# A change to a kernel

A Trainium2 kernel in raw Bass. Each change is traced through the code before it is run; then its result is given, and at the end why.

## The inputs

From the reference program:

~~~python
D_MODEL = 1024
BATCH = 1
SEQ = 256
DEPTH = 1
CHUNK = 64
Q_BLOCK = 128
RMS_EPS = 1e-6
ROPE_THETA = 10000.0
MAX_STREAM_OFFSET_CHUNKS = 512
DA_HEADS = 8
DA_HEAD_DIM = 64
DA_QK_WIDTH = DA_HEADS * 2 * DA_HEAD_DIM
DA_V_DIM = 2 * DA_HEAD_DIM
DA_V_WIDTH = DA_HEADS * DA_V_DIM
MLA_HEADS = 8
MLA_Q_RANK = 384
MLA_KV_RANK = 256
MLA_NOPE_DIM = 128
MLA_ROPE_DIM = 64
MLA_V_DIM = 128
MLA_QK_DIM = MLA_NOPE_DIM + MLA_ROPE_DIM
MLA_V_WIDTH = MLA_HEADS * MLA_V_DIM
IN_SPLITS = (DA_QK_WIDTH, DA_QK_WIDTH, DA_V_WIDTH, MLA_Q_RANK, MLA_KV_RANK, MLA_ROPE_DIM,
             D_MODEL, D_MODEL)
IN_COLS = sum(IN_SPLITS)
D_FF = ((8 * D_MODEL // 3 + 255) // 256) * 256
RET_HEADS = 8
RET_QK_DIM = 64
RET_V_DIM = 128
DSA_HEADS = 8
DSA_HEAD_DIM = 64
DSA_KV_LATENT = 128
IDX_HEADS = 8
IDX_DIM = 64
IDX_TOPK = 256
N_BUCKETS = 32
MAX_DISTANCE = 128
N_GROUPS = 4
EXPERTS_PER_GROUP = 4
N_EXPERTS = N_GROUPS * EXPERTS_PER_GROUP
EXPERT_FF = 256
EXPERT_TOPK = 2
MOE_BLOCK = 4096
def setup_inputs(seed=0):
    out = dict(first_inputs(seed))
    for name, value in second_inputs(seed + 1).items():
        if name != "x":
            out[name + "_2"] = value
    return out
def setup_inputs(seed=0):
    import zlib
    import numpy as np
    out = dict(_drawn_inputs(seed))
    spreads = {}
    factors = {'q_a_norm': 6.802,
     'kv_a_norm': 4.676,
     'b_ada_2': 8.0,
     'norm_mix_g_2': 5.597,
     'ret_gn_g_2': 8.0,
     'dsa_kv_norm_g_2': 8.0,
     'rel_bias_2': 6.849,
     'b_gate_2': 8.0,
     'norm_ffn_g_2': 5.275,
     'b_group_router_2': 8.0,
     'b_expert_router_2': 8.0}
    for name, (base, spread) in spreads.items():
        noise = np.random.default_rng([zlib.crc32(name.encode()), seed]).standard_normal(out[name].shape)
        drawn = base * np.exp(spread * noise) if base else spread * noise
        out[name] = __import__('jax').numpy.asarray(drawn.astype(out[name].dtype))
    for name, factor in factors.items():
        out[name] = (out[name] * factor).astype(out[name].dtype)
    return out
~~~

## The kernel

This version passes the check below. Parts that the changes do not touch are left out, as marked.

~~~python
from contextlib import ExitStack
import numpy as np
import concourse.bass as bass
from concourse import mybir
F32 = mybir.dt.float32
F32R = mybir.dt.float32r
I32 = mybir.dt.int32
ALU = mybir.AluOpType
ACT = mybir.ActivationFunctionType
AX = mybir.AxisListType
P = 128
D = 1024
S = 256
NT = S // P
DK = D // P
CHUNK = 64
HEADS = 8
W = 512
UK = 2
UW = UK * W
NSLOT = 4
LEAD = 3
# ... lines 23 to 28 left out
QR, KVR, ROPE, NOPE = 384, 256, 64, 128
MLA_QK = NOPE + ROPE
C_W = QR + KVR + ROPE
QKV_W = 3 * D
DFF = 2816
EW = 256
N_FFN = DFF // EW
N_EXP = 16
# ... lines 37 to 63 left out
def shape_constants():
# ... lines 65 to 74 left out
    half = np.arange(32, dtype=np.float32)
# ... lines 76 to 91 left out
    one_hot = (bucket[None, :] == np.arange(BUCKETS)[:, None]).astype(np.float32)
    return c, one_hot
# ... lines 94 to 100 stand in the diff
    order += [(f"jn{n}", DK, "act") for n in range(9)]
    order += [(f"gt{n}", DK, "dve") for n in range(4)]
    order += [("ro0", DK, "dve"), ("ro1", DK, "dve"), ("do0", DK // 2, "dve"), ("do1", DK // 2, "dve")]
    order += [("xo0", DK, "dve"), ("xo1", DK, "dve")]
    order += [("MOE", 6 * N_EXP, None)]
    blocks, number, unit, count = {}, 0, 0, {"act": 0, "dve": 0}
    names = []
    for name, nk, engine in order:
# ... lines 109 to 112 left out
        units = -(-nk // UK)
# ... lines 114 to 119 left out
def plan_turns():
    order = [(f"x1.{g}", "dve") for g in range(4)]
# ... lines 122 to 163 left out
    turns, count, names = {}, {"act": 0, "dve": 0}, []
# ... lines 165 to 169 left out
BLOCKS, BLOCK_NAMES, N_UNITS = plan_blocks()
TURNS, TURN_NAMES = plan_turns()
class Counted:
    def __init__(self, engine, done):
        self.engine, self.done, self.n, self.shift = engine, done, 0, 0
# ... lines 175 to 182 left out
def two_blocks(nc, ins, consts, one_hot_d, small_d, lambda_d, router_d, rel_rows, out):
    ctx = ExitStack()
    with ctx:
# ... lines 186 to 195 left out
        a_hi = sb("a_hi", [P, DK, S], F32R)
        a_lo = sb("a_lo", [P, DK, S], F32R)
# ... lines 198 to 221 left out
        lin = psum("lin", [P, 4, W])
# ... lines 223 to 231 left out
        xn, _ = carve(0, NT, D)
# ... lines 233 to 237 left out
        kvb = [qkv[:, t, 0:2 * D] for t in range(NT)]
# ... lines 239 to 241 left out
        gate1 = mod[:, 2 * D:6 * D].rearrange("p (t n) -> p t n", t=NT)
        zz, bt1 = carve(0, NT, IN2_W)
        rt_t, bt2 = carve(bt1, 4, 2 * S)
        gate2, bt3 = carve(bt2, NT, 2 * D)
# ... lines 246 to 284 left out
        used = sem("units_used")
        evac = {"act": sem("blocks_evacuated_by_act"), "dve": sem("blocks_evacuated_by_dve")}
        turned = sem("turn_bank_filled")
        freed = {"act": sem("turn_bank_freed_by_act"), "dve": sem("turn_bank_freed_by_dve")}
# ... lines 289 to 300 left out
        merged = sem("merged_rows_ready")
# ... lines 302 to 314 left out
        xn_ready = sem("normalised_rows_ready")
# ... lines 316 to 340 left out
        first_rows = sem("sums_of_first_token_block")
# ... lines 342 to 373 left out
        def _(sp):
# ... lines 375 to 412 left out
            def load_mlp(name, n, moe):
# ... lines 414 to 416 left out
                pairs = (n - 3) // 2
# ... lines 418 to 476 left out
        def _(pool):
# ... lines 478 to 498 left out
            def norm_job(name):
                number, at, width, eps, n, n_act, n_dve, tokens = jobs[name]
                source = stat[:, at:at + tokens]
                if name.startswith("ret"):
                    pool.wait_ge(var_dve, n_dve)
                    source = stat[:, at + 1:at + 4:2]
                else:
                    pool.wait_ge(sq_act, n_act)
                    if n > tokens:
                        step(pool.tensor_tensor(st("ms", 2, 1), stat[:, at:at + 1], stat[:, at + 1:at + 2], ALU.add))
                        source = st("ms", 2, 1)
# ... lines 510 to 580 left out
        def _(act):
            split_at = [0]
            unit_at = [0]
            sq_at = [0]
            def split(u, shift=0, looped=False):
                s = u % NSLOT
                act.wait_ge(landed[s], 16 * (u // NSLOT + 1) + shift * 4)
                if u >= NSLOT or looped:
                    act.wait_ge(used, u - NSLOT + 1 + shift)
                act.activation(w_hi[:, s, :], raw[:, s, :], ACT.Copy).then_inc(hi_ready, 1)
            def split_to(n):
                while split_at[0] < min(n, N_UNITS):
                    split(split_at[0])
                    split_at[0] += 1
            def fill(n, until=None):
                end = unit_at[0] + n if until is None else BLOCKS[until][1] + BLOCKS[until][2]
                while unit_at[0] < end:
                    split_to(unit_at[0] + LEAD + 1)
                    unit_at[0] += 1
                    for name in BLOCK_NAMES:
                        if BLOCKS[name][1] + BLOCKS[name][2] == unit_at[0]:
                            if BLOCKS[name][3] == "act":
                                evacuate(name)
                            elif name[:2] == "gt":
                                gate_tanh(name)
            def evacuate(name):
# ... lines 607 to 613 stand in the diff
                        i = act.activation(gate1[:, t, c:c + W], lin[:, bank + t, :], ACT.Tanh,
                                           scale=st("half_r", t, 1))
# ... lines 616 to 621 stand in the diff
                        w = LOADS[name][2]
                        i = act.activation(zz[:, t, n * W:n * W + w], lin[:, bank + t, 0:w], ACT.Copy)
                i.then_inc(evac["act"], 1)
            def gate_tanh(name):
                n = int(name[2:])
                act.wait_ge(evac["dve"], BLOCKS[name][4])
                g = gate2[:, :, n * W:(n + 1) * W]
                act.activation(g, g, ACT.Tanh, scale=0.5).then_inc(tanh_ready, 1)
            def block_loop(first, pairs, target, scale=lambda t: 1.0, start=None):
                number, u0, units, _, _ = BLOCKS[first]
                assert u0 + LEAD <= split_at[0] <= u0 + 4 and unit_at[0] == u0
                def pair(i, looped):
                    for j in range(2):
                        for k in range(4):
                            u = u0 + LEAD + 4 * j + k
                            if looped or u >= split_at[0]:
                                split(u, i * 8, looped)
                            if start is not None and not looped:
                                start(4 * j + k)
                        act.wait_ge(used, i * 8 + (u0 + 4 * j + 4))
                        act.nop()
                        bank = 2 * ((number + j) % 2)
                        for t in range(NT):
                            e = act.activation(target[:, t, bass.ds(i * (2 * W) + j * W, W)],
                                               lin[:, bank + t, :], ACT.Copy, scale=scale(t))
                        e.then_inc(evac["act"], 1)
                pair(0, False)
                with act.Fori(1, pairs) as i:
                    pair(i, True)
                split_at[0] = u0 + LEAD + 8 * pairs
                unit_at[0] += 8 * pairs
            def bank_of(name):
                return turn[:, TURNS[name][0] % 2, :]
            def turned_hi(name, hi, k0, nk, scale=1.0):
# ... lines 656 to 666 stand in the diff
                for dst, src, scale in targets:
                    i = act.activation(dst, src, ACT.Copy, scale=scale)
                i.then_inc(freed["act"], 1)
            def squares(name, sources):
                for a, src in enumerate(sources):
# ... lines 672 to 675 left out
                    act.activation(act_junk[:, 0:n], src, ACT.Square, accum_out=ss(name, a)).then_inc(sq_act, 1)
            def exps(n, comps):
# ... lines 678 to 680 left out
                for j in range(comps):
                    for t in range(NT):
# ... lines 683 to 685 left out
                        if comps == 2:
                            src = sco[:, j, c]
                        elif n < 2 * HEADS:
                            src = sco[:, n % 2, c]
                        else:
                            src = dst
# ... lines 692 to 751 left out
            scale = MLA_QK ** -0.5
# ... lines 753 to 758 left out
            for i in range(HEADS + 2):
# ... lines 760 to 763 left out
                fill(MLA_FILL[i])
                if 1 <= i <= HEADS:
# ... lines 766 to 779 stand in the diff
            rows_hi("x2", 0)
            split_to(u_next + 4)
            squares("wo.1", [lin[:, b + 1, :] for b in banks])
            unit_at[0] = u_next
# ... lines 784 to 786 left out
            def silu_step(scale, u_end, shift=0):
                act.wait_ge(used, u_end + shift)
                for t in range(NT):
                    act.activation(act_s[:, t, :], lin[:, t, 0:EW], ACT.Silu, scale=scale(t)).then_inc(silud, 1)
            def mlp(name, label, n, scale=lambda t: 1.0):
                u = BLOCKS[name][1]
                turn0 = TURNS[f"{label}0"][0]
                assert split_at[0] in (u + LEAD, u + 4)
                split_to(u + 6)
                silu_step(scale, u + 4)
                split_to(u + 4 + LEAD)
                u += 4
                def one(e, u, last=False, shift=0, shift_e=0):
                    act.wait_ge(turned, turn0 + e + 1 + shift_e)
                    act.activation(b_hi[:, 0:2, :], turn[:, 0, :].rearrange("p (k n) -> p k n", k=2), ACT.Copy)\
                        .then_inc(turn_hi, 1)
                    for j in range(1 if last else 6):
                        if j == 3:
                            silu_step(scale, u + 4, shift)
                        if u + LEAD + j < N_UNITS:
                            split(u + LEAD + j, shift)
                one(0, u)
                u += 6
                pairs = (n - 3) // 2
                with act.Fori(0, pairs) as i:
                    for j in range(2):
                        one(1 + j, u + 6 * j, False, i * 12, i * 2)
                u += 12 * pairs
                for e in range(1 + 2 * pairs, n):
                    one(e, u, e == n - 1)
                    u += 2 if e == n - 1 else 6
                split_at[0] = min(u + LEAD - 1, N_UNITS)
# ... lines 819 to 825 stand in the diff
            squares("ffn.1", y_bank[1])
            act.wait_ge(x_ready, NT + 1)
            squares("u.0", [x[:, 0, :]])
            split_to(u_next + LEAD)
# ... lines 830 to 836 left out
            act.wait_ge(evac["act"], BLOCKS["jn7"][4])
# ... lines 838 to 841 left out
            for t in range(NT):
                act.activation(gate2[:, t, 0:D], zz[:, t, RG:RG + D], ACT.Tanh, scale=0.5).then_inc(tanh_ready, 1)
# ... lines 844 to 876 left out
            for i in range(HEADS + 2):
# ... lines 878 to 880 left out
                if 1 <= i <= HEADS:
# ... lines 882 to 890 stand in the diff
            act.wait_ge(x_ready, 2 * NT + 1)
            squares("v.0", [x[:, 0, :]])
            split_to(u_next + LEAD)
            rows_hi("v", 0)
# ... lines 895 to 900 left out
            act.activation(mix[0:20, 0:S], sco[0:20, 0, 0:S], ACT.Copy).then_inc(routed_out, 1)
# ... lines 902 to 910 left out
        def _(dve):
            split_at = [0]
            unit_at = [0]
# ... lines 914 to 919 left out
            def split_to(n):
                while split_at[0] < min(n, N_UNITS):
                    split(split_at[0])
                    split_at[0] += 1
            def fill(n, until=None):
                end = unit_at[0] + n if until is None else BLOCKS[until][1] + BLOCKS[until][2]
                while unit_at[0] < end:
                    split_to(unit_at[0] + LEAD + 1)
                    unit_at[0] += 1
                    for name in BLOCK_NAMES:
                        if BLOCKS[name][1] + BLOCKS[name][2] == unit_at[0] and BLOCKS[name][3] == "dve":
                            evacuate(name)
            def evacuate(name):
                number, u0, units, _, _ = BLOCKS[name]
                dve.wait_ge(used, u0 + units)
                bank = 2 * (number % 2)
                kind = name.rstrip("0123456789")
# ... lines 937 to 947 stand in the diff
                        i = dve.tensor_tensor(gate2[:, t, c], lin[:, bank + t, :], bias, ALU.add)
                    i.then_inc(done, 1)
                elif kind in ("pa", "ro"):
                    gate = gate1 if kind == "pa" else gate2
                    if kind == "ro":
                        dve.wait_ge(tanh_ready, NT + 4)
                    for t in range(NT):
                        i = dve.scalar_tensor_tensor(out=gate[:, t, c], in0=gate[:, t, c], scalar=1.0,
                                                     in1=lin[:, bank + t, :], op0=ALU.add, op1=ALU.mult)
# ... lines 957 to 975 stand in the diff
                dve.wait_ge(freed["act"], TURNS["ad5"][2])
                step(dve.tensor_tensor(tmp[:, 0, :], lin[:, bank + t, :], mod[:, 2 * D + n * W:2 * D + (n + 1) * W],
# ... lines 978 to 981 left out
                else:
                    i.then_inc(done, 1)
            def ada_part(g0, i, k):
# ... lines 985 to 987 left out
                dve.wait_ge(ada_in[k % n_s], i * (16 * DK // n_s) + (before + 16 * (k // n_s + 1)))
                if k:
                    dve.wait_ge(ada_done, i * DK + (g0 * DK + k))
                acc = mod[:, bass.ds(i * D + g0 * D, D)]
                dve.scalar_tensor_tensor(out=acc, in0=slots[k % n_s], scalar=c_col[:, k:k + 1], in1=acc,
                                         op0=ALU.mult, op1=ALU.add).then_inc(ada_done, 1)
            def block_loop(first, pairs, beside=None, start=None):
                u0 = BLOCKS[first][1]
                assert u0 + LEAD <= split_at[0] <= u0 + 4 and unit_at[0] == u0
                for k in range(8):
                    if u0 + LEAD + k >= split_at[0]:
                        split(u0 + LEAD + k)
                    if start is not None:
                        start(k)
                with dve.Fori(1, pairs) as i:
                    for k in range(8):
                        split(u0 + LEAD + k, i * 8)
                        if beside is not None:
                            beside(i - 1, k)
                split_at[0] = u0 + LEAD + 8 * pairs
                unit_at[0] += 8 * pairs
            def bank_of(name):
                return turn[:, TURNS[name][0] % 2, :]
            turn_pairs = [0]
            def turned_lo(name, hi, lo, k0, nk, scale=None):
                turn_pairs[0] += 1
                dve.wait_ge(turn_hi, turn_pairs[0])
                src = bank_of(name)[:, 0:nk * S].rearrange("p (k n) -> p k n", k=nk)
                up = hi[:, k0:k0 + nk, :].bitcast(F32)
                if scale is None:
                    i = dve.tensor_tensor(lo[:, k0:k0 + nk, :], src, up, ALU.subtract)
                else:
                    flat = "p k n -> p (k n)"
                    i = dve.scalar_tensor_tensor(out=lo[:, k0:k0 + nk, :].rearrange(flat), in0=src.rearrange(flat),
# ... lines 1022 to 1034 stand in the diff
                rotate(dve, step, tmp, v, trig[:, 0, t, :], trig[:, 1, t, :], trig[:, 2, t, :], groups)
            def row_maxima(n, comps):
# ... lines 1037 to 1047 left out
            def head_scaled(name, n, dst, width):
# ... lines 1049 to 1054 left out
                i.then_inc(freed["dve"], 1)
# ... lines 1056 to 1090 left out
            half, two, whole = mix[:, 0:64], mix[:, 64:128], mix[:, 0:128]
# ... lines 1092 to 1149 left out
            for i in range(HEADS + 2):
# ... lines 1151 to 1172 left out
                if i >= 2:
# ... lines 1174 to 1180 left out
                    j.then_inc(freed["dve"], 1)
                fill(DA_FILL[i][2])
                if i in (6, 7):
                    t = i - 6
                    dve.wait_ge(evac["act"], BLOCKS["uq2"][4])
                    v = qb[:, t, :].rearrange("p (h n) -> p h n", h=HEADS)[:, :, NOPE:MLA_QK]
                    rotate1(v.rearrange("p h (a n) -> p h a n", a=2), t, HEADS)
                    if t == 1:
                        dve.nop().then_inc(roped, 1)
            for g in range(4):
                turned_lo(f"oa.{g}", a_hi, a_lo, 2 * g, 2)
            for i in range(HEADS + 2):
# ... lines 1193 to 1196 left out
                    head_scaled(f"mo{i - 2}", HEADS + i - 2, lambda t: head_out[:, t, i - 2, :], P)
                if i < HEADS:
# ... lines 1199 to 1207 stand in the diff
            dve.wait_ge(rows_in[1], 16)
            dve.wait_ge(rows_in[2], 32)
            banks = [2 * (BLOCKS[f"wo{n}"][0] % 2) for n in range(2)]
            def wo_rows(t):
                weighted(t, [lin[:, b + t, :] for b in banks], rows[:, 1, :], "wo")
# ... lines 1213 to 1219 stand in the diff
            split_to(u_next + 4)
            dve.wait_ge(used, u_next)
            wo_rows(1)
            rows_lo("x2", 1)
            dve.wait_ge(xn_ready, 2 * NT)
            unit_at[0] = u_next
            for counted in (evac["dve"], evac["dve"], rows_used, rows_used):
                dve.nop().then_inc(counted, 1)
            def hidden(e, gate):
                dve.wait_ge(silud, 2 * e)
                for t in range(NT):
                    i = dve.scalar_tensor_tensor(out=hid[:, t, :], in0=act_s[:, t, :], scalar=gate(t),
                                                 in1=lin[:, t, EW:2 * EW], op0=ALU.mult, op1=ALU.mult)
                i.then_inc(hid_ready, 1)
            def mlp(name, n, e0, gated, beside=None, late=None):
                u = BLOCKS[name][1]
                pairs0 = turn_pairs[0]
                def gate_of(e):
                    if not gated:
                        return lambda t: rstd("x2", t)
                    if isinstance(e, int):
# ... lines 1241 to 1248 stand in the diff
                    dve.wait_ge(turn_hi, pairs0 + e + 1 + shift_e)
                    dve.tensor_tensor(b_lo[:, 0:2, :], turn[:, 0, :].rearrange("p (k n) -> p k n", k=2),
                                      b_hi[:, 0:2, :].bitcast(F32), ALU.subtract).then_inc(freed["dve"], 1)
# ... lines 1252 to 1262 left out
                pairs = (n - 3) // 2
# ... lines 1264 to 1276 left out
            wait_norm("x2")
            def gain_u():
                dve.wait_ge(freed["act"], TURNS["ad3"][2])
                dve.wait_ge(pool_rows_in[0], 16)
# ... lines 1281 to 1287 stand in the diff
            dve.wait_ge(x_ready, NT + 1)
            step(gained(0, mod[:, D:2 * D]))
            dve.wait_ge(used, u_next)
# ... lines 1291 to 1299 left out
            for counted in (rows_used, rows_used):
                dve.nop().then_inc(counted, 1)
# ... lines 1302 to 1385 left out
            for i in range(HEADS + 2):
                fill(DSA_FILL[i])
                if i < HEADS:
# ... lines 1389 to 1393 left out
                    dve.scalar_tensor_tensor(out=probs[:, h, 0, :], in0=sco[:, h, 0:SC_W], scalar=64 ** -0.5,
                                             in1=probs[:, h, 1, :], op0=ALU.mult, op1=ALU.add).then_inc(copied, 1)
# ... lines 1396 to 1399 left out
                                lambda t: zz[:, t, DQ + 64 * (i - 2):DQ + 64 * (i - 1)], 64)
                if i < HEADS:
# ... lines 1402 to 1410 stand in the diff
                                          in1=rows[:, 0, :], op0=ALU.add, op1=ALU.mult))
            fill(0, "xo0")
# ... lines 1413 to 1419 stand in the diff
                    rows_lo("v", 0)
                    split_to(u_next + 4)
                    dve.wait_ge(used, u_next)
# ... lines 1423 to 1427 left out
            dve.nop().then_inc(evac["dve"], 1)
# ... lines 1429 to 1466 left out
            dve.tensor_tensor(route_y, v2, v1, ALU.subtract).then_inc(route_in, 1)
# ... lines 1468 to 1477 left out
            step.mark(dve.tensor_tensor(per(r_em, 16), per(r_em, 16), over(route_y, 16), ALU.mult))
            step.wait()
# ... lines 1480 to 1486 stand in the diff
                weighted(t, y_bank[t], mod[:, 5 * D:6 * D])
                step.wait()
                dve.tensor_tensor(x[:, t, :], x[:, t, :], xn[:, t, :], ALU.add).then_inc(x_ready, 1)
            dve.wait_ge(x_ready, 4 * NT)
            dve.wait_ge(rows_in[1], 32)
            for t in range(NT):
                wait_norm(f"fin.{t}")
                dve.scalar_tensor_tensor(out=xn[:, t, :], in0=x[:, t, :], scalar=rstd("fin", t), in1=rows[:, 1, :],
                                         op0=ALU.mult, op1=ALU.mult).then_inc(xn_ready, 1)
        @block.tensor
        def _(pe):
            turn_at = [0]
            unit_at = [0]
# ... lines 1500 to 1503 left out
            def bank_free(name):
                number = BLOCKS[name][0]
                if number >= 2:
                    before = BLOCKS[BLOCK_NAMES[number - 2]]
                    pe.wait_ge(evac[before[3]], before[4])
            def left(name):
                kind = name.rstrip("0123456789")
# ... lines 1511 to 1513 left out
            def product_unit(name, part, shift=0, first=None, tokens=(0, 1)):
                number, u0, units, _, _ = BLOCKS[name]
# ... lines 1516 to 1523 left out
                for k in range(min(UK, nk_all - part * UK)):
                    kt = part * UK + k
                    start, stop = kt == 0, kt == nk_all - 1
                    for t in tokens:
                        c = slice(t * P, (t + 1) * P)
                        i = three(lin[:, 2 * (number % 2) + t, 0:width], hi[:, k0 + kt, c], lo[:, k0 + kt, c],
                                  wh[:, k, 0:width], wl[:, k, 0:width], start, stop)
# ... lines 1531 to 1547 stand in the diff
                    for name in BLOCK_NAMES:
                        _, u0, units, _, _ = BLOCKS[name]
                        if u0 <= unit_at[0] < u0 + units:
                            if unit_at[0] == u0:
# ... lines 1552 to 1562 stand in the diff
                    for j in range(2):
# ... lines 1564 to 1570 stand in the diff
                turn_at[0] += 1
                if number >= 2:
                    _, engine, count = TURNS[TURN_NAMES[number - 2]]
                    pe.wait_ge(freed[engine], count)
                return turn[:, number % 2, :]
            def turn_all(name, sources):
                b = turn_bank(name)
                at = 0
                for src in sources:
                    n, m = src.shape[-1], src.shape[0]
                    i = pe.transpose(b[0:n, at:at + m], src, ident[0:m, 0:m])
                    at += m
                i.then_inc(turned, 1)
            def turn_rows(label, source, n_k=DK):
# ... lines 1585 to 1596 stand in the diff
            def col(v, k, n=P):
                return v[:, k * n:(k + 1) * n]
            def scores(bank, q, k):
# ... lines 1600 to 1608 left out
            def ada_sums(n0, n1):
                pe.wait_ge(ada_done, DK * ((n1 + 1) // 2))
                for n in range(n0, n1):
# ... lines 1612 to 1621 stand in the diff
            def turn_qk(h):
                turn_all(f"qk{h}", [qkv[:, t, c + h * P:c + (h + 1) * P] for c in (0, D) for t in range(NT)])
# ... lines 1624 to 1627 left out
            for i in range(HEADS + 2):
# ... lines 1629 to 1631 left out
                if i < HEADS:
                    pe.wait_ge(freed["act"], TURNS[f"qk{i}"][2])
# ... lines 1634 to 1645 left out
                if i >= 2:
                    h = i - 2
                    pe.wait_ge(freed["act"], TURNS[f"dap{h}"][2])
                    weigh(f"dao{h}", probs_t[:, h % 2, :], [va[t][:, h * P:(h + 1) * P] for t in range(NT)], P)
                fill(DA_FILL[i][2])
            ada_sums(0, 4)
# ... lines 1652 to 1658 stand in the diff
            turn_all("kr", [lat[:, t, QR + KVR:C_W] for t in range(NT)])
            pairs_freed("oa.3")
# ... lines 1661 to 1665 left out
            for i in range(HEADS + 2):
                if i + 2 < HEADS:
                    turn_mq(i + 2)
                if i < HEADS:
                    n = HEADS + i
                    pe.wait_ge(freed["act"], TURNS[f"mq{i}"][2])
# ... lines 1672 to 1683 left out
                if i >= 2:
                    h = i - 2
                    pe.wait_ge(freed["act"], TURNS[f"mp{h}"][2])
                    weigh(f"mo{h}", probs_t[:, h % 2, :], [kvb[t][:, 2 * P * h + P:2 * P * (h + 1)] for t in range(NT)],
                          P)
# ... lines 1689 to 1706 stand in the diff
                    for half in range(2):
                        pe.wait_ge(lo_ready, u + 2 * half + 2 + shift)
                        s = (u + 2 * half) % NSLOT
                        for k in range(4):
                            kt = 4 * half + k
# ... lines 1712 to 1716 left out
                        i.then_inc(used, 2)
                def first_gate_up(u):
                    for t in range(NT):
                        for half in range(2):
                            pe.wait_ge(lo_ready, u + 2 * half + 2)
                            s = (u + 2 * half) % NSLOT
                            for k in range(4):
                                kt = 4 * half + k
                                c = slice(t * P, (t + 1) * P)
                                rh, rl = (v[:, s:s + 2, k * EW:(k + 1) * EW] for v in (w_hi, w_lo))
# ... lines 1727 to 1736 stand in the diff
                    pe.wait_ge(freed["dve"], freed0 + e)
                    pe.wait_ge(lo_ready, u + 2)
                    for t in range(NT):
                        c = slice(t * P, (t + 1) * P)
                        for k in range(2):
# ... lines 1742 to 1746 left out
                            if t == 1:
                                i.then_inc(used, 1)
                        if t == 0:
                            i.then_inc(first_rows, 1)
                def turn_hidden(e, shift_e=0):
                    pe.wait_ge(hid_ready, hid0 + e + 1 + shift_e)
# ... lines 1753 to 1776 left out
                pairs = (n - 3) // 2
# ... lines 1778 to 1794 left out
            def banks_free(last):
                for engine in ("act", "dve"):
                    done = [BLOCKS[n][4] for n in BLOCK_NAMES if BLOCKS[n][3] == engine
                            and BLOCKS[n][1] <= BLOCKS[last][1]]
                    pe.wait_ge(evac[engine], max(done))
# ... lines 1800 to 1813 stand in the diff
            pe.wait_ge(lat_ready, 3 * NT)
            turn_all("lt", [zz[:, t, DKV:DKV + P] for t in range(NT)])
            pe.wait_ge(freed["act"], TURNS["lt"][2])
# ... lines 1817 to 1826 left out
            pe.wait_ge(freed["act"], TURNS["lat"][2])
            turn_all("dt4", [probs_t[:, t, 0:P] for t in range(NT)] + [zz[:, t, DKV:DKV + P] for t in range(NT)])
            for i in range(HEADS + 1):
                if i < HEADS:
                    pe.wait_ge(freed["act"], TURNS[f"rt{i // 2}"][2])
# ... lines 1832 to 1854 left out
            for i in range(HEADS + 2):
# ... lines 1856 to 1867 left out
                if i >= 2:
                    h = i - 2
                    pe.wait_ge(freed["act"], TURNS[f"dsp{h}"][2])
                    weigh(f"dso{h}", probs_t[:, h % 2, :], [dv[:, t, :] for t in range(NT)], 64)
# ... lines 1872 to 1904 stand in the diff
            "w_gate_2", "b_gate_2", "w_o_2", "norm_ffn_g_2", "w_exp_gate_2", "w_exp_up_2", "w_exp_down_2",
            "norm_final_g_2"]
def kernel(**inputs):
# ... lines 1908 to 1922 left out
    for name, value in [(n, a[n]) for n in _WEIGHTS] + list(packed.items()):
        arrays[f"in_{name}_dram"] = value
        aps[name] = nc.dram_tensor(f"in_{name}_dram", value.shape, mybir.dt.from_np(value.dtype),
                                   kind="ExternalInput").ap()
# ... lines 1927 to 1932 left out
~~~

## The check

Each version is built for the chip and then run in the instruction-level simulator with its race detector on. The run must end, and the outputs must be finite and agree with the reference within bounds. A version can fail by a data race, a semaphore race, a deadlock, NaN or inf, wrong values, a read of memory that it has not written, or a refusal by the build. The simulator fills memory that was never written with NaN and refuses most reads of bytes that still belong to an earlier tile.

## Change 1, to the kernel above

~~~diff
--- before.py
+++ after.py
@@ -94,7 +94,7 @@
 def plan_blocks():
     order = [(f"in{n}", DK, "act") for n in range(11)]
     order += [(f"uq{n}", QR // P, "act") for n in range(3)]
-    order += [(f"ukv{n}", KVR // P, "dve") for n in range(4)]
+    order += [(f"ukv{n}", KVR // P, "act") for n in range(4)]
     order += [("in11", DK, "act")]
     order += [(f"{n}", DK, "dve") for n in ("pa0", "pa1", "pb0", "pb1", "wo0", "wo1")]
     order += [("FFN", 6 * N_FFN, None)]
@@ -607,7 +607,8 @@
                 number, u0, units, _, _ = BLOCKS[name]
                 act.wait_ge(used, u0 + units)
                 bank = 2 * (number % 2)
-                kind, n = name[:2], int(name[2:])
+                kind = name.rstrip("0123456789")
+                n = int(name[len(kind):])
                 for t in range(NT):
                     if kind == "in" and n >= 8:
                         c = (n - 8) * W
@@ -616,6 +617,8 @@
                     elif kind == "in":
                         c, w = (n - 6) * W, IN1[n][1]
                         i = act.activation(lat[:, t, c:c + w], lin[:, bank + t, 0:w], ACT.Copy, scale=rstd("x1", t))
+                    elif kind == "ukv":
+                        i = act.activation(kvb[t][:, n * W:(n + 1) * W], lin[:, bank + t, :], ACT.Copy)
                     elif kind == "uq":
                         i = act.activation(qb[:, t, n * W:(n + 1) * W], lin[:, bank + t, :], ACT.Copy)
                     else:
@@ -656,11 +659,11 @@
                 act.wait_ge(turned, TURNS[name][0] + 1)
                 src = bank_of(name)[:, 0:nk * S].rearrange("p (k n) -> p k n", k=nk)
                 act.activation(hi[:, k0:k0 + nk, :], src, ACT.Copy, scale=scale).then_inc(turn_hi, 1)
-            def rows_hi(label, t):
+            def rows_hi(label, t, scale=1.0):
                 for g in (2 * t, 2 * t + 1):
                     act.wait_ge(turned, TURNS[f"{label}.{g}"][0] + 1)
                     act.activation(a_hi[:, 4 * (g % 2):4 * (g % 2) + 4, t * P:(t + 1) * P],
-                                   bank_of(f"{label}.{g}").rearrange("p (k n) -> p k n", k=4), ACT.Copy)\
+                                   bank_of(f"{label}.{g}").rearrange("p (k n) -> p k n", k=4), ACT.Copy, scale=scale)\
                         .then_inc(turn_hi, 1)
             def turned_copy(name, targets):
                 act.wait_ge(turned, TURNS[name][0] + 1)
@@ -766,14 +769,18 @@
                     probs_out(f"mp{i - 1}", i - 1, "mo")
             for g in range(4):
                 turned_hi(f"ob.{g}", a_hi, 2 * g, 2)
-            fill(0, "pb1")
-            for g in range(4):
-                turned_hi(f"mg.{g}", a_hi, 2 * g, 2, 0.5)
+            fill(0, "pb0")
+            u_next = BLOCKS["wo0"][1]
+            split_to(u_next + LEAD)
+            rows_hi("mg", 0, 0.5)
+            split_to(u_next + 4)
+            rows_hi("mg", 1, 0.5)
+            unit_at[0] = u_next
             fill(0, "wo0")
             u_next = BLOCKS["FFN"][1]
             split_to(u_next)
             banks = [2 * (BLOCKS[f"wo{n}"][0] % 2) for n in range(2)]
-            act.wait_ge(first_rows, 1)
+            act.wait_ge(first_rows, 2)
             squares("wo.0", [lin[:, b, :] for b in banks])
             split_to(u_next + LEAD)
             act.wait_ge(used, u_next)
@@ -819,7 +826,7 @@
                 unit_at[0] = u
             act.wait_ge(rstd_ready, jobs["x2"][0] + 1)
             mlp("FFN", "ffn", N_FFN, lambda t: rstd("x2", t))
-            act.wait_ge(first_rows, 2)
+            act.wait_ge(first_rows, 3)
             squares("ffn.0", y_bank[0])
             u_next = BLOCKS["jn0"][1]
             act.wait_ge(used, u_next)
@@ -882,9 +889,13 @@
                     probs_out(f"dsp{i - 1}", i - 1, "dso")
             turned_hi("de.0", b_hi, 0, 2)
             turned_hi("de.1", b_hi, 2, 2)
-            fill(0, "do1")
-            for g in range(4):
-                turned_hi(f"mh.{g}", a_hi, 2 * g, 2, 0.5)
+            fill(0, "do0")
+            u_next = BLOCKS["xo0"][1]
+            split_to(u_next + LEAD - 1)
+            rows_hi("mh", 0, 0.5)
+            split_to(u_next + 4)
+            rows_hi("mh", 1, 0.5)
+            unit_at[0] = u_next
             fill(0, "xo0")
             u_next = BLOCKS["MOE"][1]
             split_to(u_next)
@@ -937,11 +948,7 @@
                 n = int(name[len(kind):])
                 c = slice(n * W, (n + 1) * W)
                 done = evac["dve"]
-                if kind == "ukv":
-                    for t in range(NT):
-                        i = dve.tensor_copy(kvb[t][:, c], lin[:, bank + t, :])
-                    i.then_inc(done, 1)
-                elif kind == "gt":
+                if kind == "gt":
                     dve.wait_ge(rows_in[2], 48)
                     bias = rows[:, 2 + n // 2, (n % 2) * W:(n % 2) * W + W]
                     for t in range(NT):
@@ -957,19 +964,33 @@
                     i.then_inc(done, 1)
                 elif kind in ("pb", "do"):
                     gate = gate1 if kind == "pb" else gate2
-                    cb = slice(D + n * W, D + (n + 1) * W)
                     for t in range(NT):
-                        i = dve.scalar_tensor_tensor(out=gate[:, t, cb], in0=gate[:, t, cb], scalar=1.0,
-                                                     in1=lin[:, bank + t, :], op0=ALU.add, op1=ALU.mult)
-                    i.then_inc(done, 1)
-                    dve.wait_ge(done, BLOCKS[name][4])
-                    for t in range(NT):
-                        dve.tensor_tensor(gate[:, t, c], gate[:, t, c], gate[:, t, cb], ALU.add).then_inc(merged, 1)
+                        merge_rows(name, gate, t)
+                    dve.nop().then_inc(done, 1)
                 elif kind == "wo":
                     pass
                 else:
                     for t in range(NT):
                         gated_rows(n, t, done if t == NT - 1 else None)
+            def merge_rows(name, gate, t):
+                n = int(name[2:])
+                c, cb = slice(n * W, (n + 1) * W), slice(D + n * W, D + (n + 1) * W)
+                step(dve.scalar_tensor_tensor(out=gate[:, t, cb], in0=gate[:, t, cb], scalar=1.0,
+                                              in1=lin[:, 2 * (BLOCKS[name][0] % 2) + t, :], op0=ALU.add, op1=ALU.mult))
+                dve.tensor_tensor(gate[:, t, c], gate[:, t, c], gate[:, t, cb], ALU.add).then_inc(merged, 1)
+            def merge_last(name, gate, label, next_block, count):
+                u_next = BLOCKS[next_block][1]
+                split_to(u_next)
+                dve.wait_ge(first_rows, count)
+                merge_rows(name, gate, 0)
+                split_to(u_next + 1)
+                dve.wait_ge(used, u_next)
+                merge_rows(name, gate, 1)
+                rows_lo(label, 0, 0.5)
+                split_to(u_next + 4)
+                rows_lo(label, 1, 0.5)
+                dve.nop().then_inc(evac["dve"], 1)
+                unit_at[0] = u_next
             def gated_rows(n, t, done):
                 c = slice(n * W, (n + 1) * W)
                 bank = 2 * (BLOCKS[f"xo{n}"][0] % 2)
@@ -1022,13 +1043,18 @@
                                                  scalar=scale, in1=up.rearrange(flat), op0=ALU.mult,
                                                  op1=ALU.subtract)
                 i.then_inc(freed["dve"], 1)
-            def rows_lo(label, t):
+            def rows_lo(label, t, scale=None):
                 for g in (2 * t, 2 * t + 1):
                     turn_pairs[0] += 1
                     dve.wait_ge(turn_hi, turn_pairs[0])
                     part = (slice(None), slice(4 * (g % 2), 4 * (g % 2) + 4), slice(t * P, (t + 1) * P))
-                    dve.tensor_tensor(a_lo[part], bank_of(f"{label}.{g}").rearrange("p (k n) -> p k n", k=4),
-                                      a_hi[part].bitcast(F32), ALU.subtract).then_inc(freed["dve"], 1)
+                    src = bank_of(f"{label}.{g}").rearrange("p (k n) -> p k n", k=4)
+                    if scale is None:
+                        i = dve.tensor_tensor(a_lo[part], src, a_hi[part].bitcast(F32), ALU.subtract)
+                    else:
+                        i = dve.scalar_tensor_tensor(out=a_lo[part], in0=src, scalar=scale, in1=a_hi[part].bitcast(F32),
+                                                     op0=ALU.mult, op1=ALU.subtract)
+                    i.then_inc(freed["dve"], 1)
             def wait_norm(name):
                 dve.wait_ge(rstd_ready, jobs[name][0] + 1)
             def rotate1(v, t, groups):
@@ -1199,9 +1225,8 @@
                     row_sums(HEADS + i)
             for g in range(4):
                 turned_lo(f"ob.{g}", a_hi, a_lo, 2 * g, 2)
-            fill(0, "pb1")
-            for g in range(4):
-                turned_lo(f"mg.{g}", a_hi, a_lo, 2 * g, 2, 0.5)
+            fill(0, "pb0")
+            merge_last("pb1", gate1, "mg", "wo0", 1)
             fill(0, "wo0")
             u_next = BLOCKS["FFN"][1]
             split_to(u_next)
@@ -1213,7 +1238,7 @@
                 add_normed("wo", t)
                 dve.wait_ge(x_ready, t + 1)
                 gained(t, rows[:, 2, :]).then_inc(xn_ready, 1)
-            dve.wait_ge(first_rows, 1)
+            dve.wait_ge(first_rows, 2)
             wo_rows(0)
             split_to(u_next + LEAD - 1)
             rows_lo("x2", 0)
@@ -1241,8 +1266,10 @@
                         return lambda t: st("gates", N_EXP * t + e, 1)
                     return lambda t: stat[:, bass.ds(e + (cols["gates"][0] + N_EXP * t), 1)]
                 assert split_at[0] in (u + LEAD, u + 4)
+                if not gated:
+                    split_to(u + 6)
+                hidden(e0 + 1, gate_of(0))
                 split_to(u + 6)
-                hidden(e0 + 1, gate_of(0))
                 split_to(u + 4 + LEAD)
                 u += 4
                 def one(e, u, last=False, shift=0, shift_e=0, beside=None):
@@ -1281,7 +1308,7 @@
                 step(dve.scalar_tensor_tensor(out=mod[:, D:2 * D], in0=mod[:, D:2 * D], scalar=1.0, in1=rows[:, 0, :],
                                               op0=ALU.add, op1=ALU.mult))
             mlp("FFN", N_FFN, 0, False, lambda i, k: ada_part(2, i, k), gain_u)
-            dve.wait_ge(first_rows, 2)
+            dve.wait_ge(first_rows, 3)
             u_next = BLOCKS["jn0"][1]
             weighted(0, y_bank[0], rows[:, 3, :], "ffn")
             add_normed("ffn", 0)
@@ -1402,9 +1429,8 @@
                     row_sums(2 * HEADS + i)
             turned_lo("de.0", b_hi, b_lo, 0, 2)
             turned_lo("de.1", b_hi, b_lo, 2, 2)
-            fill(0, "do1")
-            for g in range(4):
-                turned_lo(f"mh.{g}", a_hi, a_lo, 2 * g, 2, 0.5)
+            fill(0, "do0")
+            merge_last("do1", gate2, "mh", "xo0", 4)
             dve.wait_ge(rows_in[0], 32)
             dve.wait_ge(freed["act"], TURNS["ad9"][2])
             step(dve.scalar_tensor_tensor(out=mod[:, 4 * D:5 * D], in0=mod[:, 4 * D:5 * D], scalar=1.0,
@@ -1413,7 +1439,7 @@
             u_next = BLOCKS["MOE"][1]
             split_to(u_next)
             dve.wait_ge(evac["dve"], BLOCKS["xo0"][4])
-            dve.wait_ge(first_rows, 3)
+            dve.wait_ge(first_rows, 5)
             for t in range(NT):
                 if t == 1:
                     split_to(u_next + LEAD - 1)
@@ -1480,7 +1506,7 @@
             step(dve.tensor_tensor(st("gates"), r_oh, r_em, ALU.add))
             mlp("MOE", N_EXP, N_FFN, True)
             dve.wait_ge(freed["act"], TURNS["ad11"][2])
-            dve.wait_ge(first_rows, 4)
+            dve.wait_ge(first_rows, 6)
             for t in range(NT):
                 if t == 1:
                     dve.wait_ge(used, N_UNITS)
@@ -1531,17 +1557,20 @@
                 if 1 in tokens:
                     i.then_inc(used, 1)
                 return i
-            def block_by_rows(name, label=None, ready=None):
-                for part in range(4):
+            def block_by_rows(name, label=None, *rows_from):
+                bank_free(name)
+                units = BLOCKS[name][2]
+                for part in range(units):
                     i = product_unit(name, part, tokens=(0,))
                     if label is not None and part == 2:
-                        turn_second(label, ready)
+                        turn_second(label, *rows_from)
                 if label is None:
                     i.then_inc(first_rows, 1)
                 else:
                     pairs_freed(f"{label}.3")
-                for part in range(4):
+                for part in range(units):
                     product_unit(name, part, tokens=(1,))
+                unit_at[0] += units
             def fill(n, until=None):
                 end = unit_at[0] + n if until is None else BLOCKS[until][1] + BLOCKS[until][2]
                 while unit_at[0] < end:
@@ -1552,11 +1581,11 @@
                                 bank_free(name)
                             product_unit(name, unit_at[0] - u0)
                     unit_at[0] += 1
-            def block_loop(first, pairs, label, ready):
+            def block_loop(first, pairs, label, rows_count):
                 number, u0, units, engine, count = BLOCKS[first]
                 for before in BLOCK_NAMES[max(0, number - 2):number]:
                     pe.wait_ge(evac[BLOCKS[before][3]], BLOCKS[before][4])
-                block_by_rows(first, label, ready)
+                block_by_rows(first, label, rows_count)
                 for part in range(4):
                     product_unit(first, part, 0, (number + 1, u0 + 4))
                 with pe.Fori(1, pairs) as i:
@@ -1564,7 +1593,7 @@
                         pe.wait_ge(evac[engine], i * 2 + (count - 2 + j))
                         for part in range(4):
                             product_unit(first, part, i * 8, (number + j, u0 + 4 * j))
-                unit_at[0] += 8 * pairs
+                unit_at[0] += 8 * pairs - 4
             def turn_bank(name):
                 number = TURNS[name][0]
                 assert number == turn_at[0], (name, number, turn_at[0])
@@ -1585,12 +1614,15 @@
                 for g in range(-(-n_k // 2)):
                     turn_all(f"{label}.{g}", [source(t, k) for k in range(2 * g, min(n_k, 2 * g + 2))
                                               for t in range(NT)])
-            def turn_first(label, t):
+            def turn_block(label, t, source, ready, count):
+                pe.wait_ge(ready, count + t)
                 for g in (2 * t, 2 * t + 1):
-                    turn_all(f"{label}.{g}", [col(xn[:, t, :], k) for k in range(4 * (g % 2), 4 * (g % 2) + 4)])
-            def turn_second(label, ready):
-                pe.wait_ge(xn_ready, ready)
-                turn_first(label, 1)
+                    turn_all(f"{label}.{g}", [col(source[:, t, :], k) for k in range(4 * (g % 2), 4 * (g % 2) + 4)])
+            def turn_first(label, count, source=xn, ready=xn_ready):
+                turn_block(label, 0, source, ready, count)
+                pairs_freed(f"{label}.1")
+            def turn_second(label, count, source=xn, ready=xn_ready):
+                turn_block(label, 1, source, ready, count)
             def pairs_freed(name):
                 _, engine, count = TURNS[name]
                 pe.wait_ge(freed[engine], count)
@@ -1612,10 +1644,8 @@
                     pe.matmul(turn_bank(f"ad{n}"), ones[:, :].broadcast_to([P, P]), mod[:, n * W:(n + 1) * W],
                               start=True, stop=True).then_inc(turned, 1)
             pe.wait_ge(tables_in, 16)
-            pe.wait_ge(xn_ready, 1)
-            turn_first("x1", 0)
-            pairs_freed("x1.1")
-            block_loop("in0", 3, "x1", NT)
+            turn_first("x1", 1)
+            block_loop("in0", 3, "x1", 1)
             fill(0, "in7")
             pe.wait_ge(roped_qk, 1)
             pe.wait_ge(evac["act"], BLOCKS["in7"][4])
@@ -1652,7 +1682,7 @@
             pe.wait_ge(freed["dve"], TURNS["dao7"][2])
             turn_rows("oa", lambda t, k: head_out[:, t, k, :])
             pe.wait_ge(roped, 1)
-            pe.wait_ge(evac["dve"], BLOCKS["ukv3"][4])
+            pe.wait_ge(evac["act"], BLOCKS["ukv3"][4])
             qh = [qb[:, t, :].rearrange("p (h n) -> p h n", h=HEADS) for t in range(NT)]
             for g in range(4):
                 turn_all(f"mr{g}", [qh[t][:, 2 * g + a, NOPE:MLA_QK] for a in range(2) for t in range(NT)])
@@ -1689,18 +1719,13 @@
             pe.wait_ge(freed["dve"], TURNS["mo7"][2])
             turn_rows("ob", lambda t, k: head_out[:, t, k, :])
             pairs_freed("ob.3")
-            fill(0, "pb1")
-            pe.wait_ge(merged, 2 * NT)
-            turn_rows("mg", lambda t, k: col(gate1[:, t, :], k))
-            pairs_freed("mg.3")
-            fill(0, "wo0")
-            bank_free("wo1")
+            fill(0, "pb0")
+            block_by_rows("pb1")
+            turn_first("mg", NT + 1, gate1, merged)
+            block_by_rows("wo0", "mg", NT + 1, gate1, merged)
             block_by_rows("wo1")
-            unit_at[0] += 4
-            pe.wait_ge(xn_ready, NT + 1)
-            turn_first("x2", 0)
-            pairs_freed("x2.1")
-            def mlp(name, label, n, hid0, rows_label, ready, beside=lambda t, half: None):
+            turn_first("x2", NT + 1)
+            def mlp(name, label, n, hid0, rows_label, count, beside=lambda t, kt: None):
                 u = BLOCKS[name][1]
                 turn0, _, freed0 = TURNS[f"{label}0"]
                 def gate_up(u, shift=0):
@@ -1727,10 +1752,10 @@
                                 i = three(lin[:, t, :].rearrange("p (a n) -> p a n", a=2), a_hi[:, kt, c],
                                           a_lo[:, kt, c], rh, rl, kt == 0, kt == DK - 1)
                                 if (t, kt) == (0, 5):
-                                    turn_second(rows_label, ready)
+                                    turn_second(rows_label, count)
+                                beside(t, kt)
                             if t == 1:
                                 i.then_inc(used, 2)
-                            beside(t, half)
                         if t == 0:
                             pairs_freed(f"{rows_label}.3")
                 def last_down(e, u):
@@ -1800,14 +1825,12 @@
                     pe.wait_ge(freed[engine], max(TURNS[n][2] for n in TURN_NAMES[:turn_at[0]]
                                                   if TURNS[n][1] == engine))
             banks_free("pb1")
-            mlp("FFN", "ffn", N_FFN, 0, "x2", 2 * NT)
+            mlp("FFN", "ffn", N_FFN, 0, "x2", NT + 1)
             pe.wait_ge(one_hot_in, 16)
             b = turn_bank("bv")
             pe.matmul(b[0:HEADS, 0:SC_W], rel_bias[:, :], mix[0:BUCKETS, :], start=True, stop=True).then_inc(turned, 1)
-            pe.wait_ge(xn_ready, 2 * NT + 1)
-            turn_first("u", 0)
-            pairs_freed("u.1")
-            block_loop("jn0", 4, "u", 3 * NT)
+            turn_first("u", 2 * NT + 1)
+            block_loop("jn0", 4, "u", 2 * NT + 1)
             ada_sums(4, 8)
             fill(0, "jn8")
             ada_sums(8, 12)
@@ -1872,33 +1895,28 @@
             pe.wait_ge(freed["dve"], TURNS["dso7"][2])
             turn_rows("de", lambda t, k: col(zz[:, t, DQ:DQ + W], k), 4)
             pairs_freed("de.1")
-            fill(0, "do1")
-            pe.wait_ge(merged, 4 * NT)
-            turn_rows("mh", lambda t, k: col(gate2[:, t, :], k))
-            pairs_freed("mh.3")
-            fill(0, "xo0")
-            bank_free("xo1")
+            fill(0, "do0")
+            block_by_rows("do1")
+            turn_first("mh", 3 * NT + 1, gate2, merged)
+            block_by_rows("xo0", "mh", 3 * NT + 1, gate2, merged)
             block_by_rows("xo1")
-            unit_at[0] += 4
-            pe.wait_ge(xn_ready, 3 * NT + 1)
-            turn_first("v", 0)
-            pairs_freed("v.1")
+            turn_first("v", 3 * NT + 1)
             pe.wait_ge(route_lo, 1)
             pe.wait_ge(copied, HEADS)
-            def route(t, half):
-                if (t, half) == (0, 1):
+            def route(t, kt):
+                if (t, kt) == (0, DK - 1):
                     pairs_freed("v.3")
                     for k in range(DK):
                         m = three(sco[0:20, 0, 0:S], router_hi[:, k, :], router_lo[:, k, :], a_hi[:, k, :],
                                   a_lo[:, k, :], k == 0, k == DK - 1)
                     m.then_inc(routed, 1)
-                if (t, half) == (1, 0):
+                if (t, kt) == (1, 1):
                     pe.wait_ge(routed_out, 1)
                     for b in range(NT):
                         m = pe.transpose(sco[:, 1, b * 20:b * 20 + 20], mix[0:20, b * P:(b + 1) * P], ident[0:20, 0:20])
                     m.then_inc(routed, 1)
             banks_free("xo0")
-            mlp("MOE", "moe", N_EXP, N_FFN, "v", 4 * NT, route)
+            mlp("MOE", "moe", N_EXP, N_FFN, "v", 3 * NT + 1, route)
 _WEIGHTS = ["x", "positions", "w_in", "w_uq", "w_ukv", "w_proj_a", "w_proj_b", "w_o", "w_ffn_gate", "w_ffn_up",
             "w_ffn_down", "ln_mix_pre", "ln_mix_post", "ln_ffn_pre", "ln_ffn_post", "c_2", "w_ada_2", "b_ada_2",
             "norm_mix_g_2", "w_in_2", "ret_gn_g_2", "w_dsa_kv_up_2", "rel_bias_2", "w_ret_out_2", "w_dsa_out_2",
~~~

### Trace

1. Hunks in order.
 - plan_blocks: ukv0-3 move from "dve" to "act".
 - ACT evacuate: kind comes from rstrip, and a ukv branch writes kvb from lin.
 - rows_hi takes a scale. ACT handles mg and mh by rows_hi instead of turned_hi. first_rows waits become 2 and 3.
 - DVE: the ukv branch goes, merge_rows and merge_last arrive, rows_lo takes a scale, first_rows waits are renumbered, and mlp's first hidden is reordered for the gated case.
 - PE: block_by_rows takes over bank_free and unit_at. turn_block/turn_first/turn_second take source and semaphore. The ukv3 wait moves to evac["act"]. pb1, wo0, do1 and xo0 run by rows. beside is called per kt.

2. ukv. KVR/P = 2 k-tiles, so each block is one unit. bank_free uses `evac[before[3]], before[4]`, which follows the plan. The kvb reader wait is now `pe.wait_ge(evac["act"], BLOCKS["ukv3"][4])`. Does ACT overwrite q/k in qkv too early? It waits on used after the ukv product, and PE issued its qk transposes earlier in a queue whose matmuls complete in order. Pool's rotation of q/k precedes `pe.wait_ge(roped_qk, 1)`, so that write is ordered as well. "in11".rstrip gives "in", 11. lin to SBUF by ACT Copy is legal. The ACT fills inside the DA loop are left out, so their interleaving with PE is not visible. uq, already an ACT block, uses the same fill pattern.

3. first_rows. Unlabelled block_by_rows calls and last_down increment it: pb1 gives 1, wo1 2, FFN 3, do1 4, xo1 5, MOE 6. The waits are DVE 1, 2, 3, 4, 5, 6 and ACT 2, 3. These match.

4. merged. pb0 gives 1, 2 and pb1 gives 3, 4. turn_first("mg", 3) waits for 3 and turn_second for 4. do0 gives 5, 6 and do1 7, 8; the waits are 3*NT+1 = 7, then 8. For xn_ready: x1 waits 1, 2; x2 3, 4; u 5, 6; v 7, 8, the same values as before.

5. merge_rows. Its scalar_tensor_tensor is under step and the next add reads its result. Is the removed `dve.wait_ge(done, ...)` needed for gate[c], written by pa? PE's bank_free for pb0 waits evac of pa0, and pb1 waits pa1; DVE then waits used or first_rows, so those writes are ordered. The tanh of in11 is ordered through bank_free of pa1. For do, `dve.wait_ge(tanh_ready, NT + 4)` in the ro blocks comes first.

6. `dve.nop().then_inc(done, 1)`. The Trainium skill's PSUM page warns that a nop's increment can fire while an engine instruction is in flight. What does evac guard here? It guards the lin banks. The last lin read is the second step(...), awaited before the nop. The trailing add touches SBUF only and has its own merged increment. In merge_last the same holds for row 1, with rows_lo between. The freed count guards those turn banks.

7. pb1/wo0 schedule, with pb1 at unit q and wo0 at q+4. After fill(pb0) ACT and DVE have split to q+3. ACT split_to(q+7): unit q+3 needs used q (met); q+4 needs q+1; q+6 needs q+3. PE's token-0 pass needs lo of q..q+3. DVE's split_to(q+4) supplies the last before it waits first_rows 1. Token 1 then raises used to q+4. DVE merges row 0, splits q+4 (hi needs used q+1), waits used q+4, merges row 1, then waits for turn_hi.
 PE waits merged 3 and turns mg.0 and mg.1. ACT copies, DVE rows_lo frees, PE passes pairs_freed("mg.1"). wo0 parts 0-3 need lo up to q+8. ACT's split_to(q+8) precedes rows_hi 1, and DVE's split_to(q+8) precedes rows_lo 1. Part 2 then turns mg.2 and mg.3 with merged at 4. pairs_freed("mg.3") is met by DVE. No cycle.

8. a_hi/a_lo overlap. rows_hi mg 0 writes columns 0:128 after turned, which follows all of pb1 on PE. rows_hi mg 1 writes 128:256 while PE reads 0:128 for token 0; the token-1 pass stands behind pairs_freed. merge row 0 reads bank 2*(n%2) while PE writes the +1 bank, so no bank is shared.

9. do1/xo0, with xo0 at r and do1 at r-2 (two units). fill(do0) leaves splits at r+1. ACT split_to(r+2) needs used r-2, which do0's end gives. DVE's split_to(r) and split_to(r+1) do nothing. After rows_lo 0, split_to(r+4) needs used r-1 and r, both given by do1. PE part 0 needs lo r+1, already present. do1 reads b_hi, so writing mh into a_hi disturbs nothing. xo1's bank_free waits do1's evac, given by the closing nop.

10. Counters. turn_pairs rises by four for mg and four for mh, as before, and rows_hi posts four turn_hi each. Turn order is unchanged, so turn_bank's assert holds. block_loop adds 4 inside and `8 * pairs - 4` outside. wo1's own +4 is now inside block_by_rows.

11. rows_lo with scale. scalar_tensor_tensor gets out [P,4,128] with row step 256, one PSUM input and one SBUF input. turned_lo flattens its operands for this instruction; here the destination cannot be flattened. Is a two-level free pattern legal? The Trainium skill gives no per-instruction limit for it, and no printed line refuses it. Arithmetic: hi = round(0.5 src), lo = 0.5 src - hi, correct.

12. mlp gated reorder. hidden now precedes split_to(u+6). If split_at were u+3, PE's first_gate_up would lack lo u+4 and hang. For MOE `split_to(u_next + 4)` ran after rows_lo("v", 0), so split_at = u+4. silu_step needs used u+4, which needs only those units. FFN keeps split_to(u+6) first.

13. route. (0, 7) is the same point as before. At (1, 1) PE waits routed_out before posting used for that half. ACT posts routed_out ahead of its mlp, whose assert bounds split_at by u+4, so its splits need used of at most u. No cycle. The sco and mix accesses keep their routed/routed_out waits.

14. Weighing. No printed line gives a fault. The riskiest new access is DVE reading pb1 row 0 from lin while PE continues; `dve.wait_ge(first_rows, count)` and separate banks close it. Remaining doubts are the stt pattern and ACT's unseen DA fills. The forecast is a pass.

Verdict before the run: it passes the check (chance of passing: 82 in 100).

### Result

The version passed the check.

## Why change 1 passed

A near version deadlocked:

~~~text
DeadlockException: Deadlock detected!
simulate(): machine quiescent with 24 timeline(s) still parked — deadlock:
  core 0 I-1964: parked on SemWait { wait: SyncWait { sync_type: semaphore, id: 109, ant_name: Some("turn_bank_filled"), wait_mode: sem_ge_imm, wait_value: Some(95), wait_reg: None }, receive_overhead_ns: 8 }
  core 0 I-3474: parked on SemWait { wait: SyncWait { sync_type: semaphore, id: 112, ant_name: Some("turned_hi_ready"), wait_mode: sem_ge_imm, wait_value: Some(37), wait_reg: None }, receive_overhead_ns: 7 }
[cut]
~~~

From that version to this one:

~~~diff
--- before.py
+++ after.py
@@ -1582,9 +1582,9 @@
                             product_unit(name, unit_at[0] - u0)
                     unit_at[0] += 1
-            def block_loop(first, pairs, label, count):
+            def block_loop(first, pairs, label, rows_count):
                 number, u0, units, engine, count = BLOCKS[first]
                 for before in BLOCK_NAMES[max(0, number - 2):number]:
                     pe.wait_ge(evac[BLOCKS[before][3]], BLOCKS[before][4])
-                block_by_rows(first, label, count)
+                block_by_rows(first, label, rows_count)
                 for part in range(4):
                     product_unit(first, part, 0, (number + 1, u0 + 4))
~~~

The easiest place to break is a name inside the PE `block_loop`. Its body runs `number, u0, units, engine, count = BLOCKS[first]` and then `block_by_rows(first, label, rows_count)`. In the near version the parameter was also called `count`, so the unpacking replaced the row threshold with the block's evacuation count before it reached `turn_second` and `pe.wait_ge(ready, count + t)`.

For `in0` both values are 1, so nothing shows. For `jn0` the printed "act" entries before it are eleven `in`, three `uq`, four `ukv` and `in11`, 19 in all, so its count is likely 20. PE would then wait for `xn_ready` at 21, where `2 * NT + 1` asks for 6. The rows of x1, x2 and u bring it to 6, and the later ones stand behind this block.

PE never fills `u.2`. The parked waits on "turn_bank_filled" at 95 and "turned_hi_ready" at 37 are likely ACT's `rows_hi` and DVE's `rows_lo` for that turn; the message names neither, and the PE wait is not among the lines shown. The name `rows_count` keeps both values apart: the old one for the loop's evac waits, the new one for the rows. The rule is Python scoping in the code.

The trace in hindsight. The forecast was right. Step 4 comes nearest the decision: its u threshold holds only because `rows_count` survives the unpacking in `block_loop`. Step 10 looked at that function for unit counts alone, so the name reuse was left untested; step 14 named another access as riskiest, which is closed by `dve.wait_ge(first_rows, count)` for row 0.

Recounted: `first_rows` 1 to 6, `merged` 3, 4, 7, 8, the splits up to q+8 and the `8 * pairs - 4` all agree with the code. Step 2 rested partly on the left-out DA fills. Step 11 left the unflattened `scalar_tensor_tensor` pattern open; the result shows build and simulator accept it. The chip was not run.

To carry over. When a change passes a new parameter through a builder function, check that no assignment in its body, a tuple unpacking included, rebinds that name before its use. Try a later caller, since at the first the two values may be equal.
